# Transformer block: differential and top-k sparse attention, then squared-ReLU MLP

A Trainium2 kernel in Tile, and a series of changes to it. Each change is traced through the code, then its result is given.

The kernel normalizes 1024 tokens, projects them, runs a differential attention and a sparse attention over the 256 best-scored keys, adds the residual and finishes with a squared-ReLU MLP. Matrix products use operands split into a high and a low float32r part, and `PASSES` multiplies three of the four combinations into PSUM. The top-k threshold of each row is found bit by bit: `topk_round` tries a bit of a float32 pattern held as int32 in `vbits`, counts scores on VectorE and ScalarE, and keeps or undoes the bit. The MLP's up projection uses seven block products per tile; each step is queued by `do` with a time and a sequence number, which place the issue of loads, splits, `relu2` calls and stores. Tile derives the waits from the issued accesses, and pools with tags such as `big`, `wst` and `whl` share their slots among tiles.

## The inputs

The reference program's inputs, by name, type and shape:

~~~text
x: float32 [1, 1024, 1024]
w_in: float32 [1, 1024, 3656]
w_out: float32 [1, 1024, 1024]
w_up: float32 [1, 1024, 4096]
w_down: float32 [1, 4096, 1024]
g_pre_mix: float32 [1, 1024]
g_post_mix: float32 [1, 1024]
g_pre_mlp: float32 [1, 1024]
g_post_mlp: float32 [1, 1024]
g_diff_sub: float32 [1, 128]
lambda_q1: float32 [1, 64]
lambda_k1: float32 [1, 64]
lambda_q2: float32 [1, 64]
lambda_k2: float32 [1, 64]
~~~

## The kernel

This version passes the check below. Parts that the changes do not touch are left out, as marked.

~~~python
import math
from contextlib import ExitStack
from itertools import chain, cycle, repeat
import numpy as np
import concourse.bass as bass
import concourse.tile as tile
from concourse import mybir
from concourse.masks import make_identity
F32 = mybir.dt.float32
F32R = mybir.dt.float32r
BF16 = mybir.dt.bfloat16
I32 = mybir.dt.int32
AF = mybir.ActivationFunctionType
ALU = mybir.AluOpType
AX = mybir.AxisListType
PSUM = bass.MemoryType.PSUM
DRAM = bass.MemoryType.DRAM
P = 128
D = 1024
S = 1024
NB = S // P
KT = D // P
FF = 4096
HD = 64
NH = 8
NDH = 4
TOPK = 256
EPS = 1e-6
NEGBIG = -3.3e38
MASK = 2.0 ** 100
IDX_SCALE = (8 ** -0.5) * (64 ** -0.5)
LAM_INIT = 0.8 - 0.6 * math.exp(-0.3 * 0)
INV_FREQ = np.array(
# ... lines 34 to 38 left out
def bcast_rows(ap, n):
    return bass.AP(tensor=ap.tensor, offset=ap.offset, ap=[[0, P], [1, n]])
def hybrid_block(ctx, tc, a):
    nc = tc.nc
    V, A, G, T = nc.vector, nc.scalar, nc.gpsimd, nc.tensor
    ld = nc.sync
    dram = ctx.enter_context(tc.tile_pool(name="dram", bufs=1, space=DRAM))
    cst = ctx.enter_context(tc.tile_pool(name="cst", bufs=1, side="left"))
    wp = ctx.enter_context(tc.tile_pool(name="wp", bufs=3, side="left"))
    sm = ctx.enter_context(tc.tile_pool(name="sm", bufs=6, side="left"))
    ps = ctx.enter_context(tc.tile_pool(name="ps", bufs=1, space=PSUM))
    hs = ExitStack()
    hp = hs.enter_context(tc.tile_pool(name="hp", bufs=8, side="left"))
    ats = ExitStack()
    scp = ats.enter_context(tc.tile_pool(name="scp", bufs=1, side="right"))
    at = ats.enter_context(tc.tile_pool(name="at", bufs=1, side="right"))
    p1s = ExitStack()
    p1 = p1s.enter_context(tc.tile_pool(name="p1", bufs=1, side="right"))
    def psS(name):
        return ps.tile([P, 2, 512], F32, tag="s", bufs=2, name=name)
    def psM(name):
        return ps.tile([P, 512], F32, tag="mm", bufs=4, name=name)
    def scratch(name, shape):
        return dram.tile(shape, F32, name=name)
# ... lines 63 to 74 left out
    ident = cst.tile([P, P], F32, name="ident")
    make_identity(nc, ident)
    mhalf = cst.tile([P, 1], F32, name="mhalf")
    V.memset(mhalf, -0.5)
    gt = lambda name: wp.tile([P, D], F32, tag="g", bufs=1, name=name)
    def rstd_of(ss, n, r=None):
        m = sm.tile([P, 1], F32, name="rs_m")
        G.tensor_scalar(m, ss, 1.0 / n, EPS, op0=ALU.mult, op1=ALU.add)
        if r is None:
            r = sm.tile([P, 1], F32, name="rs_r")
        G.tensor_tensor(r, m, mhalf, op=ALU.pow)
        return r
    def hi_act(o, i):
        A.activation(o, i, AF.Copy)
    def cp(eng, o, i):
        if eng is A:
            A.activation(o, i, AF.Copy)
        elif eng is V:
            V.tensor_copy(o, i)
        else:
            G.tensor_scalar(o, i, 1.0, 1.0, op0=ALU.mult, op1=ALU.mult)
    hi_eng = chain([A, A], repeat(G))
    lo_eng = cycle([G, G, V])
    rope_eng = cycle([G, G, A])
    diff_eng = cycle([A, V])
    def hi_next(o, i):
        cp(next(hi_eng), o, i)
    def split_w(src, dst_hi, dst_lo, hi, lo_eng=V):
        st = wp.tile([P, D], F32, tag="wst", bufs=2, name="wst")
        ld.dma_start(st, src)
        hi(dst_hi, st)
        for c in range(0, D, 512):
            lo_eng.tensor_sub(dst_lo[:, c:c + 512], st[:, c:c + 512], dst_hi[:, c:c + 512].bitcast(F32))
    def load_w(src, hi, tag="whl", bufs=3, pool=None, lo_eng=V):
        w = (pool or wp).tile([P, 2, D], F32R, tag=tag, bufs=bufs, name="w_" + tag)
        split_w(src, w[:, 0, :], w[:, 1, :], hi, lo_eng)
        return w
    hT = [[hp.tile([P, 2, S], F32R, tag="big", name=f"hT{g}{p}") for p in range(2)] for g in range(4)]
    g_preT = cst.tile([P, KT], F32, name="g_preT")
    r_pre = cst.tile([P, NB], F32, name="r_pre")
    ones = at.tile([P, S], F32, tag="vt", bufs=3, name="ones")[:, :P]
    V.memset(ones, 1.0)
    cosT = p1.tile([P, S], F32, name="cosT")
    sinT = p1.tile([P, S], F32, name="sinT")
    def hTs(part, kt, t0, t1):
        return hT[kt // 2][part][:, kt % 2, t0:t1]
    PASSES = ((0, 0), (0, 1), (1, 0))
    def proj_T(w, t0, t1, m=P):
        p = psM("pj")
        wv = [w[:, i, :].rearrange("p (k c) -> p k c", k=KT) for i in range(2)]
# ... lines 125 to 131 left out
    def rope_mm(name):
        return p1.tile([P, 2, 512], F32, tag="rope", bufs=2, name=name)
    def rope_hl(name):
        return p1.tile([P, 2, 512], F32R, tag="hl", bufs=2, name=name)
    def pair_pieces(tile0, dst, scale, halves=((0, 512), (512, 1024))):
        lists = []
        for grp in range(2):
            pieces = []
            lists.append(pieces)
            box = {}
            def load(i, grp=grp, box=box):
                box.setdefault("w", []).append(load_w(a["wq"][tile0 + 2 * grp + i], hi_next, lo_eng=next(lo_eng)))
            def mul(o, p, t):
                if scale is None:
                    V.tensor_mul(o, p, t)
                else:
                    V.scalar_tensor_tensor(o, p, scale, t, op0=ALU.mult, op1=ALU.mult)
# ... lines 149 to 177 left out
    def v_split(vt, pv, tb):
        r = r_pre[:, tb:tb + 1]
        A.activation(vt[:, :, 0, :], pv, AF.Copy, scale=r)
        V.scalar_tensor_tensor(vt[:, :, 1, :], pv, r, vt[:, :, 0, :].bitcast(F32), op0=ALU.mult, op1=ALU.subtract)
    def v_pieces(chunk0, heads, dst, chunks=(0, 1)):
# ... lines 183 to 185 left out
        for c in chunks:
            pieces = []
            lists.append(pieces)
            box = {}
            def load(i, c=c, box=box):
                box.setdefault("w", []).append(load_w(a["wv"][chunk0 + c, i], hi_next, lo_eng=next(lo_eng)))
            def piece(q, c=c, box=box):
# ... lines 193 to 203 left out
                vt = p1.tile([P, 2 * nh, 2, dv], F32R, tag="hl", bufs=2, name="vt")
# ... lines 205 to 215 left out
        def __init__(self, pieces):
            self.p = pieces
            self.n = 0
            self.run = None
            self.loaded = set()
        def preload(self):
            self._load(2)
        def left(self):
            return sum(1 for k, _ in self.p[self.n:] if k == "mm")
        def _load(self, upto):
            for j in range(min(upto, len(self.p))):
                if self.p[j][0] == "load" and j not in self.loaded:
                    self.loaded.add(j)
                    self.p[j][1]()
# ... lines 230 to 243 left out
        def step(self):
            while self.part():
                pass
# ... lines 247 to 251 left out
    NK = HD + 8
    NV = 256 + NK
# ... lines 254 to 263 left out
    for kt in range(KT):
        if kt % 3 == 0:
            grp[kt // 3] = wp.tile([P, 2, D], F32R, tag="whl", bufs=3, name="wv0")
            wst = at.tile([P, D], F32, tag="kst", bufs=3, name="wst0")
        w = grp[kt // 3][:, :, (kt % 3) * NV:(kt % 3 + 1) * NV]
        ws = wst[:, (kt % 3) * NV:(kt % 3 + 1) * NV]
        xs = at.tile([P, S], F32, tag=("P", "pt")[kt % 2], bufs=3, name="xs")
# ... lines 271 to 290 left out
    csk = at.tile([P, NB, 2, HD], F32, tag="vt", bufs=3, name="csk")
    widx = cst.tile([P, NB, 8], F32, name="widx")
    mk_ = rope_mm("mmk").rearrange("p a (b c) -> p a b c", c=HD)
    def x_row(tb):
        xt = at.tile([P, D], F32, tag=("P", "pt")[tb % 2], bufs=3, name="xt")
# ... lines 296 to 298 left out
        junk = at.tile([P, D], BF16, tag="jk", bufs=1, name="junk")
        ss = sm.tile([P, 1], F32, name="ss")
        A.activation(junk, xt, AF.Square, accum_out=ss)
        rstd_of(ss, D, r_pre[:, tb:tb + 1])
    def v0_end(q):
        vt = p1.tile([P, 2, 2, 2, P], F32R, tag="hl", bufs=2, name="vt")
# ... lines 305 to 325 left out
    def r_half(t0):
        p = psM("pr")
        for j in range(4):
            rb = at.tile([P, P], F32, tag="ot", bufs=2, name="rb")
# ... lines 330 to 351 left out
    wsgn = cst.tile([P, NB, 8], F32, name="wsgn")
    wabs = cst.tile([P, NB, 8], F32, name="wabs")
    A.activation(wsgn, widx, AF.Sign)
    A.activation(wabs, widx, AF.Abs)
    tri = scp.tile([P, S], BF16, name="tri")
# ... lines 357 to 359 left out
    def seg(n):
        n = max(n, 256)
        return [(0, n)] if n <= 512 else [(0, n // 2), (n // 2, n)]
    def s_view(s, n):
        return s[:, 0, :n] if n <= 512 else s[:, :, :n // 2]
    def f_view(t, n):
        return t[:, :n] if n <= 512 else t[:, :n].rearrange("p (a b) -> p a b", a=2)
    for _ in range(10):
        dense.step()
    KI = []
    for part in range(2):
        t = at.tile([P, S], F32R, tag="kst", bufs=3, name=f"KI{part}")
# ... lines 372 to 374 left out
    TBS = ((3, 5, 6), (2, 4, 7))
    score = {}
    def idx_unit(i, ist, hook=None):
        n = (i + 1) * P
        Q = at.tile([P, NH, P], F32R, tag="pt", bufs=3, name="QI")
        ld.dma_start(Q.bitcast(F32), q_i_d[:, :, i * P:(i + 1) * P].rearrange("h c t -> c h t"))
        sc = scp.tile([P, n], F32, name=f"score{i}")
        score[i] = sc
        for h in range(NH):
# ... lines 384 to 387 left out
            r = at.tile([P, S], F32, tag="P", bufs=3, name="rl")
# ... lines 389 to 401 left out
    NT = len(TBS[0])
    ON_DVE = (0,)
    nvec, vbits = [], []
    for gr in range(2):
        nv = cst.tile([P, NT], F32, name=f"nvec{gr}")
        for j, i in enumerate(TBS[gr]):
            V.memset(nv[:, j:j + 1], (i + 1) * P - (1 if j in ON_DVE else 2) * TOPK + 0.5)
        nvec.append(nv)
        vbits.append(cst.tile([P, NT], I32, name=f"vbits{gr}"))
    cnt = lambda name: sm.tile([P, NT], F32, tag="cnt", bufs=4, name=name)
    junk_b = lambda: at.tile([P, S], BF16, tag="jk", bufs=1, name="jk")
    junk_d = lambda: at.tile([P, 512], BF16, tag="jkd", bufs=1, name="jkd")
    def count_dve(gr, op, thr):
        c = cnt("cn")
        for j, i in enumerate(TBS[gr]):
            n = (i + 1) * P
            V.tensor_scalar(junk_b()[:, :n], score[i], thr if isinstance(thr, float) else thr[:, j:j + 1], None,
                            op0=op, op1=ALU.add, accum_out=c[:, j:j + 1])
        return c
    def topk_start(gr):
        c = count_dve(gr, ALU.is_ge, 0.0)
        V.tensor_scalar(vbits[gr], c, TOPK - 0.5, -1.0, op0=ALU.is_lt, op1=ALU.mult)
    def topk_round(gr, b):
        v = vbits[gr]
        t = sm.tile([P, NT], I32, tag="tb", bufs=3, name="tbits")
        V.tensor_scalar(t, v, 1 << b, None, op0=ALU.bitwise_xor)
        f = cnt("f")
        for j, i in enumerate(TBS[gr]):
            n = (i + 1) * P
            if j in ON_DVE:
                V.tensor_scalar(junk_d()[:, :n], score[i], t[:, j:j + 1].bitcast(F32), None, op0=ALU.is_lt,
                                op1=ALU.add, accum_out=f[:, j:j + 1])
            else:
                A.activation(junk_b()[:, :n], score[i], AF.Sign, bias=t[:, j:j + 1].bitcast(F32), scale=-1.0,
                             accum_out=f[:, j:j + 1])
        m = sm.tile([P, NT], I32, tag="mi", bufs=2, name="mi")
        V.tensor_tensor(m, f, nvec[gr], op=ALU.is_le)
        V.scalar_tensor_tensor(v, m, b, v, op0=ALU.logical_shift_left, op1=ALU.bitwise_xor)
    def topk_end(gr):
        v = vbits[gr]
        d = sm.tile([P, NT], I32, tag="dd", bufs=2, name="dd")
        V.tensor_scalar(d, v, 0.0, -2.0, op0=ALU.is_lt, op1=ALU.mult)
        V.tensor_scalar(d, d, 1.0, None, op0=ALU.add)
        c2 = sm.tile([P, NT], I32, tag="c2", bufs=2, name="c2")
        V.tensor_tensor(c2, v, d, op=ALU.add)
        c = count_dve(gr, ALU.is_ge, c2.bitcast(F32))
        V.scalar_tensor_tensor(d, c, TOPK - 0.5, d, op0=ALU.is_ge, op1=ALU.mult)
        V.tensor_tensor(v, v, d, op=ALU.add)
    mk = {}
    def topk_mask1(gr, j):
# ... lines 452 to 454 left out
        se = at.tile([P, 2, S], BF16, tag="pt", bufs=3, name="te")
        s_, e_ = se[:, 0, :n], se[:, 1, :n]
        u_ = at.tile([P, S], F32, tag="pt", bufs=3, name="tu")[:, :n]
# ... lines 458 to 463 left out
        mk[i] = s_, e_, u_, f
    def topk_mask2(gr, j):
        i = TBS[gr][j]
        n = (i + 1) * P
        s_, e_, u_, f = mk[i]
        V.tensor_scalar(s_, s_, 0.0, MASK, op0=ALU.is_ge, op1=ALU.mult)
        V.scalar_tensor_tensor(u_, u_, f[:, 2:3], e_, op0=ALU.is_le, op1=ALU.mult)
        V.scalar_tensor_tensor(score[i], u_, -MASK, s_, op0=ALU.mult, op1=ALU.add)
    def seq(gr):
        r = [lambda: topk_start(gr)]
        r += [lambda b=b: topk_round(gr, b) for b in range(30, -1, -1)]
        r.append(lambda: topk_end(gr))
        for j in range(NT):
            r += [lambda j=j: topk_mask1(gr, j), lambda j=j: topk_mask2(gr, j)]
        return r
    seqs = [seq(0), seq(1)]
    nh_ = [0]
    def hook(inst):
        nh_[0] += 1
        if nh_[0] % 6 == 1:
            with tc.issue_after(inst.ins):
                seqs[0].pop(0)()
# ... lines 486 to 498 left out
    lam4 = cst.tile([P, 4, HD], F32, name="lam4")
    for j, nm in enumerate(("lambda_q1", "lambda_k1", "lambda_q2", "lambda_k2")):
        ld.dma_start(lam4[:, j, :], bcast_rows(a[nm], HD))
    ls = cst.tile([P, 4], F32, name="ls")
# ... lines 503 to 506 left out
    neglam = cst.tile([P, 1], F32, name="neglam")
    V.tensor_sub(neglam, ls[:, 3:4], ls[:, 2:3])
    V.tensor_scalar(neglam, neglam, -LAM_INIT, None, op0=ALU.add)
    g_sub = cst.tile([P, P], F32, name="g_sub")
# ... lines 511 to 521 left out
    def one_p():
        np_[0] += 1
        if np_[0] % 4 == 0:
            return gt("pg")
        return at.tile([P, S], F32, tag="P", bufs=3, name="p1")
    def two_p(wide):
        if wide:
            t = wp.tile([P, 2, S], F32, tag="whl", bufs=3, name="p2")
            return [t[:, 0, :], t[:, 1, :]]
        return [one_p() for m in range(2)]
    diff_kv = {}
    anchor = []
    def diff_load(h):
        ks = []
        for m in range(2):
            k = at.tile([P, S], F32R, tag="kst", bufs=3, name="Kd")
# ... lines 538 to 540 left out
        for b in range(2):
            t = at.tile([P, 4, 2 * P], F32R, tag="vt", bufs=3, name="Vd")
# ... lines 543 to 545 left out
    def diff_A(h, i, box):
# ... lines 547 to 550 left out
        Q = at.tile([P, 4, P], F32R, tag="qd", bufs=3, name="Qd")
# ... lines 552 to 554 left out
        st = sm.tile([P, 8], F32, tag="st", bufs=4, name="st")
# ... lines 556 to 564 left out
    def flush(n):
        while len(pvq) > n:
            pvq.pop(0)()
    def diff_groups(h, i, box):
        p, st, v = box["p"], box["st"], box["v"]
        for k0 in range(0, i + 1, 4):
# ... lines 571 to 575 left out
            hl = at.tile([P, 2, 512], F32R, tag="pt", bufs=3, name="pthl")
# ... lines 577 to 590 left out
    def diff_end(h, i, o, st):
        ot = at.tile([P, 2, P], F32, tag="ot", bufs=2, name="ot")
        A.activation(ot[:, 0, :], o[:, P:2 * P], AF.Copy, scale=st[:, 4:5])
        V.scalar_tensor_tensor(ot[:, 1, :], o[:, :P], st[:, 4:5], ot[:, 0, :], op0=ALU.mult, op1=ALU.add)
        ss = sm.tile([P, 1], F32, name="ssd")
# ... lines 596 to 603 left out
    def run_steps(share):
        nonlocal done_steps
        while done_steps < min(len(steps), share ** 0.9 * len(steps)):
            with tc.issue_after(anchor[-3].ins):
                steps[done_steps]()
            done_steps += 1
    LAG = 2
    LEAD = 2
# ... lines 612 to 634 left out
    p2 = p2s.enter_context(tc.tile_pool(name="p2", bufs=1, side="right"))
    mixA = [hp.tile([P, 2, 4, 2 * P], F32R, tag="big", name=f"mixA{g}") for g in range(4)]
    wo = {}
    def load_wo(half):
        wo[half] = [[hp.tile([P, 2, D], F32R, tag="big", name=f"wo{half}{p}{g}") for g in range(2)] for p in range(2)]
        for ct in range(4):
            split_w(a["wo"][half * 4 + ct], wo[half][0][ct // 2][:, ct % 2, :], wo[half][1][ct // 2][:, ct % 2, :], hi_act, (V, (V, G)[ct % 2])[half])
    dsa_kv = {}
    def dsa_load(h):
        k = at.tile([P, S], F32R, tag="kst", bufs=3, name="Ka")
        ld.dma_start(k.bitcast(F32), k_a_d[h])
        v = at.tile([P, NB, P], F32R, tag="vt", bufs=3, name="Va")
        ld.dma_start(v.bitcast(F32), v_a_d[h].rearrange("b p c -> p b c"))
        dsa_kv[h] = k, v
    def dsa_A(h, g, wide, box):
# ... lines 650 to 652 left out
        Q = at.tile([P, 2, 2 * P], F32R, tag="qd", bufs=3, name="Qa")
# ... lines 654 to 658 left out
        for q in range(2):
            i = 2 * g + q
            n = (i + 1) * P
            st = sm.tile([P, 4], F32, tag="st2", bufs=6, name="st2")
# ... lines 663 to 669 left out
    def dsa_groups(h, g, box):
        pp, v = box["pp"], box["v"]
        for g2 in range(g + 1):
# ... lines 673 to 675 left out
            hl = pool.tile([P, 2, 512], F32R, tag="pt", bufs=2 if pool is p2 else 3, name="ptahl")
# ... lines 677 to 701 left out
    def dsa_end(h, g, o):
        ot = at.tile([P, 256], F32, tag="ot", bufs=2, name="ota")
# ... lines 704 to 709 left out
    def outB_load(tb):
        m = p2.tile([P, 512], F32, tag="mb", bufs=2, name="mb")
# ... lines 712 to 715 left out
        hl = p2.tile([P, 2, 512], F32R, tag="mbhl", bufs=2, name="mbhl")
# ... lines 717 to 721 left out
    LEAD = 3
    LAG = 3
    ng = 0
    def outB_all():
        hl = outB_load(0)
        for tb in range(NB):
            for ch in range(2):
# ... lines 729 to 737 left out
                yt = p2.tile([P, 512], F32, tag="yt", bufs=2, name="yt")
# ... lines 739 to 745 left out
    filler = outB_all()
    total = sum(2 * (2 * g + 1) * 2 + (g + 1) * 8 for _, g in units)
    due = 0.0
    def fill(c):
        nonlocal due
        if ng < 1:
            return
        due += c / total * 192
        while due >= 1:
            due -= 1
            if next(filler, "end") == "end":
                due = -1e9
    def sc_step(gen, nn, q):
        if next(gen, "end") != "end":
            fill(2 * (2 * units[nn][1] + q + 0.5))
    for n in range(len(units) + LEAD):
# ... lines 762 to 787 left out
    def do(t, fn, *args):
        todo.append((t, len(todo), fn, args))
    MM = 0.229
    ms = ExitStack()
    mp = ms.enter_context(tc.tile_pool(name="mp", bufs=1, side="right"))
    sp = ms.enter_context(tc.tile_pool(name="sp", bufs=1, side="right"))
    mys = ExitStack()
    my = mys.enter_context(tc.tile_pool(name="my", bufs=1, side="right"))
    late = {}
    BUFS = {"mp": 5, "hp": 8, "mp2": 4, "dn": 1}
    pool_of = lambda k: {"mp": mp, "hp": hp, **late}[k]
    def big(k, shape, name, dt=F32R):
        return pool_of(k).tile(shape, dt, tag="big", bufs=BUFS[k], name=name)
    H = {}
    def h_tiles(name, k):
        H[name] = [big(k, [P, 4, 512], f"H{name}{p}") for p in range(2)]
    h_tiles("B11", "mp")
    h_tiles("B21", "mp")
    H["B22"] = [mp.tile([P, 4, 512], F32R, tag="ul", bufs=1, name="HB220"), big("mp", [P, 4, 512], "HB221")]
    NP = FF // P // 2
    NCH = NP // 2
    nr = [0]
    def raw(src):
        nr[0] += 1
        pool, bufs = (wp, 2) if nr[0] % 3 else (sp, 1)
        t = pool.tile([P, D], F32, tag="wst", bufs=bufs, name="wst")
        ld.dma_start(t, src)
        return t
    def hi_of(w, src):
        A.activation(w[:, 0], src, AF.Copy)
    def lo_of(w, src):
        V.tensor_sub(w[:, 1], src, w[:, 0].bitcast(F32))
    def split_at(th, tl, box, k, make, src):
        def f():
            box[k] = make()
            hi_of(box[k], src())
        do(th, f)
        do(tl, lambda: lo_of(box[k], src()))
    wbox = [{} for _ in range(NP)]
    whl = lambda: wp.tile([P, 2, D], F32R, tag="whl", bufs=3, name="w_up")
    def up_weights(p, t):
        b = wbox[p]
        do(t["ra"], lambda: b.update(ra=raw(a["wu"][2 * p])))
        do(t["rb"], lambda: b.update(rb=raw(a["wu"][2 * p + 1])))
        def s_tile():
            if p == 0:
                b["s"] = my.tile([P, 4, 512], F32, tag="su", bufs=1, name="su0")
            else:
                b["s"] = big("hp", [P, 4, 512], "su", F32)
        s = lambda i: b["s"][:, i, :]
        ra = lambda i: b["ra"][:, i * 512:(i + 1) * 512]
        rb = lambda i: b["rb"][:, i * 512:(i + 1) * 512]
        do(t["s"], s_tile)
        do(t["s"], lambda: V.tensor_add(s(2), rb(0), rb(1)))
        do(t["s"] + 0.01, lambda: V.tensor_sub(s(1), ra(0), rb(0)))
        do(t["s"] + 0.02, lambda: V.tensor_sub(s(0), s(2), ra(0)))
        do(t.get("s4", t["s"] + 0.03), lambda: V.tensor_sub(s(3), ra(1), s(0)))
        split_at(*t["w1"], b, "w1", whl, lambda: b["ra"])
        split_at(*t["w2"], b, "w2", whl, lambda: b["s"][:, 0:2, :].rearrange("p a b -> p (a b)"))
        split_at(*t["w3"], b, "w3", whl, lambda: b["s"][:, 2:4, :].rearrange("p a b -> p (a b)"))
        split_at(*t["w4"], b, "w4", lambda: wp.tile([P, 2, 512], F32R, tag="g", bufs=1, name="w_a22"), lambda: rb(1))
    WHERE = {"A11": ("w1", 0), "A12": ("w1", 1), "S2": ("w2", 0), "S3": ("w2", 1),
             "S1": ("w3", 0), "S4": ("w3", 1), "A22": ("w4", 0)}
    def up_mm(o, p, l, h, first, last):
        k, i = WHERE[l]
        w = wbox[p][k][:, :, i * 512:(i + 1) * 512].rearrange("p l (k c) -> p l k c", k=4)
        for kt in range(4):
            for j, (pw, ph) in enumerate(PASSES):
                T.matmul(o, w[:, pw, kt, :], H[h][ph][:, kt, :], start=(first and kt == 0 and j == 0),
                         stop=(last and kt == 3 and j == 2), skip_group_check=True)
    g_post = gt("g_post")
    g_mlp = my.tile([P, D], F32, tag="g_mlp", bufs=1, name="g_mlp")
    ld.dma_start(g_post, bcast_rows(a["g_post_mix"], D))
    do(-1.5, lambda: ld.dma_start(g_mlp, bcast_rows(a["g_pre_mlp"], D)))
    junk = lambda name: my.tile([P, D], BF16, tag="r", bufs=1, name=name)
    M = 7.6
    E = 7 * M + 24 * MM
# ... lines 865 to 867 left out
    def block(pos, i):
# ... lines 869 to 871 left out
        def load_y():
            if pos < 2:
                if pos == 0:
                    y01.append(wp.tile([P, 2, D], F32, tag="whl", bufs=3, name="y01"))
                b["y"] = y01[0][:, pos, :]
            else:
                b["y"] = my.tile([P, D], F32, tag="y", bufs=4, name="y")
            ld.dma_start(b["y"], yb_d[row, :])
            b["ss"] = sm.tile([P, 2], F32, name="ss2")
        def load_x():
            b["x"] = my.tile([P, D], F32, tag="x", bufs=2, name="xt2")
            ld.dma_start(b["x"], a["x"][row, :])
        def mm(ch):
            b["p", ch] = psM("ya")
            for ct in range(4):
                for j, (pm, pw) in enumerate(PASSES):
                    T.matmul(b["p", ch], mixA[q][:, pm, ct, half * P:(half + 1) * P],
                             wo[0][pw][ct // 2][:, ct % 2, ch * 512:(ch + 1) * 512],
                             start=(ct == 0 and j == 0), stop=(ct == 3 and j == 2))
        cs = lambda ch: slice(ch * 512, (ch + 1) * 512)
        def add(ch):
            V.tensor_add(b["y"][:, cs(ch)], b["p", ch], b["y"][:, cs(ch)])
        def square(ch):
            A.activation(junk("jk3")[:, :512], b["y"][:, cs(ch)], AF.Square, accum_out=b["ss"][:, ch:ch + 1])
        def rs1():
            sq = sm.tile([P, 1], F32, name="sq2")
            G.tensor_add(sq, b["ss"][:, 0:1], b["ss"][:, 1:2])
            b["r1"] = rstd_of(sq, D)
        def rs2():
            b["r2"] = rstd_of(b["ss3"], D)
        def square2():
            b["ss3"] = sm.tile([P, 1], F32, name="ss3")
            A.activation(junk("jk4"), b["x"], AF.Square, accum_out=b["ss3"])
        def add_x():
            V.tensor_add(b["x"], b["x"], b["y"])
            ld.dma_start(x1_d[row, :], b["x"])
        def tr():
            for k in range(2):
                b["t", k] = psM("tr")
                for j in range(4):
                    T.transpose(b["t", k][:, j * P:(j + 1) * P], b["y"][:, k * 512 + j * P:k * 512 + (j + 1) * P], ident)
        fin = pos > NB - 4
        do(t - 3 if pos > 1 else -9 + 0.1 * pos, load_y)
        do(t + 1 if pos else -2, load_x)
        for ch in range(2):
            do(t + ch * 2.8, mm, ch)
            do((t + 3.5, t + 5.6)[ch], add, ch)
            do((t + 4.2, t + 6.3)[ch], square, ch)
        do(t + 7.2, rs1)
        do(t + 8.6, lambda: V.scalar_tensor_tensor(b["y"], b["y"], b["r1"], g_post, op0=ALU.mult, op1=ALU.mult))
        do(t + 9.9, add_x)
        do(t + 11.1, square2)
        do(t + 12.4, rs2)
        do(t + 13.8, lambda: V.scalar_tensor_tensor(b["y"], b["x"], b["r2"], g_mlp, op0=ALU.mult, op1=ALU.mult))
        tt = t + (15.2 if fin else 20.7)
        do(tt, tr)
        cols = slice(q * P, (q + 1) * P)
        ps4 = lambda k: b["t", k].rearrange("p (k t) -> p k t", k=4)
        e = tt + 1
        def keep():
            bb[q] = my.tile([P, 2, 512], F32, tag="bb", bufs=2, name="bb")
        def t_tile():
            t4[q] = big("hp", [P, 4, 512], f"t4{q}", F32)
# ... lines 935 to 940 left out
        else:
            T1, T2, T3, T4 = (lambda j=j: t4[q][:, j, :] for j in range(4))
            end = pos == NB - 1
            do(e, t_tile)
            do(e + (0.1 if fin else 0.9), lambda: V.tensor_sub(T1(), b["t", 0], bb[q][:, 0, :]))
            do(e + (0.7 if fin else 1.0), lambda: V.tensor_sub(T2(), b["t", 1], T1()))
            do(e + 0.8, lambda: A.activation(H["B22"][0][:, :, cols], ps4(1), AF.Copy))
            do(e + (2.0 if fin else 4.0), lambda: V.tensor_sub(T3(), T2(), bb[q][:, 0, :]))
            do(e + (3.3 if end else (2.6 if fin else 4.1)), lambda: V.tensor_sub(T4(), bb[q][:, 1, :], T2()))
            do(e + (6.8 if end else (3.2 if fin else 4.2)), lambda: V.tensor_sub(H["B22"][1][:, :, cols], ps4(1), H["B22"][0][:, :, cols].bitcast(F32)))
    for pos, i in enumerate((0, 1, 2, 3, 6, 4, 5, 7)):
        block(pos, i)
    def t_split(nm, q, th, tl):
        j = int(nm[1]) - 1
        cols = slice(q * P, (q + 1) * P)
        v = lambda: t4[q][:, j, :].rearrange("p (k t) -> p k t", k=4)
        do(th, lambda: A.activation(H[nm][0][:, :, cols], v(), AF.Copy))
        do(tl, lambda: V.tensor_sub(H[nm][1][:, :, cols], v(), H[nm][0][:, :, cols].bitcast(F32)))
# ... lines 959 to 969 left out
    for p in range(NP):
        for k in ("P1", "P6", "P7", "P5", "P2", "P4", "P3"):
            if (p, k) not in start:
                start[p, k] = t
                t += 12 * MM
    D0 = t
    end = {k: v + 12 * MM for k, v in start.items()}
    OPEN = E + 14.3
    ups = ExitStack()
    def open_up():
        mys.close()
        late["mp2"] = ms.enter_context(tc.tile_pool(name="mp2", bufs=1, side="right"))
        late["up"] = ups.enter_context(tc.tile_pool(name="up", bufs=1, side="right"))
        h_tiles("T1", "mp2")
        h_tiles("T4", "mp2")
    do(OPEN, open_up)
    for q in range(4):
        t_split("T1", q, OPEN + 0.3 + 0.6 * q, OPEN + 0.8 + 0.6 * q)
        t_split("T4", q, OPEN + 3.7 + 0.6 * q, OPEN + 4.4 + 0.6 * q)
    ubox = [{} for _ in range(NP)]
    def relu2(d, s):
        A.activation(d, s, AF.Relu)
        A.activation(d, d, AF.Square)
    def mlp_up(p):
        b = ubox[p]
        plain = p // 2 == NCH - 1
        evt = lambda nm: late["up"].tile([P, 512], F32, tag=nm, bufs=1, name=nm)
        def prod(k, o, l, h, first, last):
            do(start[p, k], lambda: up_mm(b[o], p, l, h, first, last))
        def ab():
            ab_ = psS("pab")
            b["a"], b["b"] = ab_[:, 0, :], ab_[:, 1, :]
        def c():
            b["c"] = psM("pc")
        def d():
            b["d"] = psM("pd")
# ... lines 1006 to 1015 left out
        def u1():
            b["u1"] = late["up"].tile([P, 2, 512], F32, tag="u1", bufs=1, name="u1")
        def u2():
            b["u2"] = late["up"].tile([P, 2, 512], F32, tag="u2", bufs=1, name="u2")
        a11, a12 = (lambda i=i: b["u1"][:, i, :] for i in range(2))
        a22, a21 = (lambda i=i: b["u2"][:, i, :] for i in range(2))
        def e1():
            b["e1"] = sp.tile([P, 512], F32, tag="e1", bufs=2, name="e1")
            A.activation(b["e1"], b["a"], AF.Copy)
        def e2():
            b["e2"] = evt("e2")
            V.tensor_add(b["e2"], b["b"], b["e1"])
        def e3():
            b["e3"] = evt("e3")
            V.tensor_add(b["e3"], b["c"], b["e2"])
        do(end[p, "P1"] + 0.01, e1)
        do(end[p, "P6"] + 0.02, e2)
        do(end[p, "P7"] + 0.02, e3)
        do(end[p, "P5"], u2)
        do(end[p, "P5"] + 0.02, lambda: V.tensor_add(a22(), b["d"], b["e3"]))
        do(end[p, "P5"] + 0.7, lambda: relu2(a22(), a22()))
        t11 = max(end[p, "P2"] + 1.05, OPEN + 0.1 if p == 0 else end[p - 1, "P3"] + 3.5)
        do(t11, u1)
        do(t11 + 0.01, lambda: relu2(a11(), b["a"]))
        do(end[p, "P3"] + 0.02, lambda: V.tensor_add(a21(), b["d"], b["e2"]))
        do(end[p, "P3"] + 1.2, lambda: relu2(a21(), a21()))
        do(end[p, "P4"] + 0.02, lambda: V.tensor_add(a12(), b["c"], b["e2"]))
        do(end[p, "P4"] + 0.65, lambda: relu2(a12(), a12()))
        z = end[p, "P3"]
        def store(src, g, th, tl):
            def hi():
                n = src().shape[1]
                b["st", g] = big("hp", [P, 4, n, 2, P], "stg")
                A.activation(b["st", g][:, :, :, 0, :], src().rearrange("p c (q t) -> p q c t", q=4), AF.Copy)
            def lo():
                st, n = b["st", g], src().shape[1]
                V.tensor_sub(st[:, :, :, 1, :], src().rearrange("p c (q t) -> p q c t", q=4), st[:, :, :, 0, :].bitcast(F32))
                for q in range(4):
                    ld.dma_start(u_d[p // 2, q, :, p % 2, g:g + n], st[:, q].bitcast(F32))
            do(th, hi)
            do(tl, lo)
        s = lambda i: b["sd"][:, i, :]
        if plain:
            store(lambda: b["u1"], 0, z - 0.85, z + 0.6)
            store(lambda: b["u2"], 2, z + 2.3, z + 3.4)
        else:
            store(lambda: b["u1"], 0, z - 0.85, z + 0.6)
            store(lambda: b["u2"][:, 0:1, :], 6, z - 3.0, z - 2.1)
            def sd():
                b["sd"] = big("hp", [P, 4, 512], "sd", F32)
                V.tensor_add(s(0), a21(), a22())
            do(z + 2.9, sd)
            do(z + 3.0, lambda: V.tensor_sub(s(1), s(0), a11()))
            do(z + 3.1, lambda: V.tensor_sub(s(2), a11(), a21()))
            do(z + 3.2, lambda: V.tensor_sub(s(3), a12(), s(1)))
            store(lambda: b["sd"][:, 0:2, :], 2, z + 4.2, z + 5.3)
            store(lambda: b["sd"][:, 2:4, :], 4, z + 5.3, z + 6.5)
    for p in range(NP):
        mlp_up(p)
    t0 = lambda p: start[p, "P1"]
    up_weights(0, {"ra": -4, "rb": -3.9, "s": 11.9, "w1": (12.0, 15.2), "w2": (15.3, 18.8),
                   "w3": (end[0, "P2"] + 0.1, end[0, "P2"] + 0.9), "w4": (E + 4.5, E + 9.8)})
    up_weights(1, {"ra": 2, "rb": 24.0, "w1": (4 * M + 4.9, 4 * M + 7), "s": U0 + 7.6, "w2": (U0 + 9.5, U0 + 10.3),
                   "w3": (U0 + 10.8, U0 + 11.6), "w4": (U0 + 13.8, U0 + 14.4)})
    up_weights(2, {"ra": U0 - 5, "rb": U0 + 9, "s": U0 + 16.5, "w1": (U0 + 17.5, U0 + 18.4), "w2": (U0 + 19.3, U0 + 20.5),
                   "w3": (U0 + 24.8, U0 + 26), "w4": (U0 + 27.6, U0 + 28.5)})
    for p in range(3, NP):
        b = t0(p - 1)
        up_weights(p, {"ra": b - 11, "rb": b - 3, "s": b + 8.9, "s4": b + 11.7, "w2": (b + 10.8, b + 12.2), "w1": (b + 13.76, b + 14.8),
                       "w3": (b + 19.3, b + 21.0), "w4": (b + 26.3, b + 27.6) if p < NP - 1 else (b + 21.6, b + 22.2)})
    UN = 42 * MM
    dbase = lambda c: D0 + 4 * UN * c
    yq, yu = [], []
    def close_up():
        ups.close()
        late["dn"] = ms.enter_context(tc.tile_pool(name="dn", bufs=1, side="right"))
    do(D0 + 3.5, close_up)
    def y_tiles():
        yu.append(big("mp2", [P, 4, 512], "yu", F32))
        for q in range(4):
            yq.append(big("mp" if q == 3 else "mp2", [P, 4, 512], f"yq{q}", F32))
    do(D0 + 0.5, y_tiles)
    LEFT = {"A11": 0, "A12": 1, "S1": 2, "S2": 3, "S3": 4, "S4": 5, "A22": 6}
    rbox = [[{}, {}] for _ in range(NCH)]
    PLACE = {"y": ("hp", "hp"), "x": ("hp", "hp"), "z": ("mp", "mp")}, {"y": ("hp", "hp"), "x": ("dn", "mp"), "z": ("hp", "hp")}
    half = lambda w, i: w[:, :, i * 512:(i + 1) * 512]
    def down_weights(c, times):
        for j in range(2):
            b, tm = rbox[c][j], times[j]
            f = 4 * c + 2 * j
            def both(b=b, f=f):
                t = big("hp", [P, 2, D], "wst2", F32)
                for i, nm in enumerate(("ra", "rb")):
                    b[nm] = t[:, i, :]
                    ld.dma_start(b[nm], a["wd"][f + i])
            if "r" in tm:
                do(tm["r"], both)
            else:
                do(tm["ra"], lambda b=b, f=f: b.update(ra=raw(a["wd"][f])))
                do(tm["rb"], lambda b=b, f=f: b.update(rb=raw(a["wd"][f + 1])))
            def b11(j=j, b=b):
                if j == 0:
                    rbox[c][0]["b11"] = big("mp", [P, 2, 2, 512], "wd_b")
                b["b"] = rbox[c][0]["b11"][:, j]
                hi_of(b["b"], b["ra"][:, :512])
            do(tm["b"][0], b11)
            do(tm["b"][1], lambda b=b: lo_of(b["b"], b["ra"][:, :512]))
            lo_, hi_ = slice(0, 512), slice(512, D)
            def t13(b=b):
                V.tensor_sub(b["ra"][:, lo_], b["ra"][:, hi_], b["ra"][:, lo_])
                V.tensor_sub(b["ra"][:, hi_], b["rb"][:, hi_], b["ra"][:, hi_])
            def t24(b=b):
                V.tensor_sub(b["rb"][:, hi_], b["rb"][:, hi_], b["ra"][:, lo_])
                V.tensor_sub(b["rb"][:, lo_], b["rb"][:, lo_], b["rb"][:, hi_])
            mk = lambda k, j=j: (lambda: big(PLACE[c % 2][k][j], [P, 2, D], "wd_" + k))
            split_at(*tm["x"], b, "wx", mk("x"), lambda b=b: b["rb"])
            do(tm["t13"], t13)
            do(tm["t24"], t24)
            split_at(*tm["y"], b, "wy", mk("y"), lambda b=b: b["ra"])
            split_at(*tm["z"], b, "wz", mk("z"), lambda b=b: b["rb"])
    def right_of(c, j, r):
        b = rbox[c][j]
        if r == "B11":
            return b["b"]
        k, i = {"T1": ("wy", 0), "T3": ("wy", 1), "B21": ("wx", 0), "B22": ("wx", 1), "T4": ("wz", 0), "T2": ("wz", 1)}[r]
        return half(b[k], i)
    nu = [0]
    def down_left(box, c, q, n):
        box["l"] = []
        for j in range(2):
            nu[0] += 1
            pool, tag, bufs = (wp, "whl", 3) if nu[0] % 4 else (mp, "ul", 1)
            t = pool.tile([P, n, 2, P], F32R, tag=tag, bufs=bufs, name="ul")
            ld.dma_start(t.bitcast(F32), u_d[c, q, :, j, :n])
            box["l"].append(t)
    def down_mm(o, left, l, right, first, last):
        for j in range(2):
            for i, (pl, pr) in enumerate(PASSES):
                T.matmul(o, left[j][:, l, pl, :], right[j][:, pr, :],
                         start=(first and j == 0 and i == 0), stop=(last and j == 1 and i == 2), skip_group_check=True)
    t15 = t0(NP - 1)
    def left_time(n):
        if n == 0:
            return t15 + 13.8
        if n == 1:
            return t15 + 16.6
        return D0 + UN * (n - 1) + 0.05
    def unit(c, q):
# ... lines 1164 to 1166 left out
        def banks():
            ab = psS("qab")
            b.update(a=ab[:, 0, :], b=ab[:, 1, :], c=psM("qc"), d=psM("qd"))
        do(t, banks)
        y1, y5, y3, y4_ = (lambda i=i: yq[q][:, i, :] for i in range(4))
        y2 = lambda: yu[0][:, q, :]
        def mm(k, o, l, r, first, last):
            do(t + 6 * MM * k, lambda: down_mm(b[o], b["l"], LEFT[l], [right_of(c, j, r) for j in range(2)], first, last))
        def add(k, y, o, new=True):
            def f():
                if c == 0 and new:
                    A.activation(y(), b[o], AF.Copy)
                else:
                    V.tensor_add(y(), b[o], y())
            do(t + 6 * MM * (k + 1) + 0.02, f)
        mm(0, "a", "A11", "B11", True, False)
        add(0, y2, "a")
        mm(1, "c", "S3", "T3", True, False)
        add(1, y4_, "c")
        mm(2, "d", "S1", "T1", True, False)
        add(2, y4_, "d", False)
        mm(3, "a", "A12", "B21", False, True)
        add(3, y1, "a")
        mm(4, "b", "S2", "T2", True, True)
        add(4, y2, "b", False)
        mm(5, "c", "A22", "T4", False, True)
        add(5, y3, "c")
        mm(6, "d", "S4", "B22", False, True)
        add(6, y5, "d")
        if c == NCH - 2:
            do(t + UN + 1.5, lambda: V.tensor_add(yq[q][:, 1:4, :], yq[q][:, 1:4, :], y2()[:, None, :].to_broadcast([P, 3, 512])))
    for c in range(NCH - 1):
        for q in range(4):
            unit(c, q)
    def shift(b, t):
        return {k: tuple(b + x for x in v) if isinstance(v, tuple) else b + v for k, v in t.items()}
    down_weights(0, [
        shift(t15, {"ra": -11, "rb": -3, "b": (3.0, 4.0), "t13": 4.4, "y": (5.6, 6.6), "x": (9.0, 10.5), "t24": 12.9, "z": (14.1, 15.3)}),
        shift(t15, {"r": -10, "b": (3.5, 4.1), "t13": 6.0, "y": (8.0, 9.4), "x": (10.1, 11.7), "t24": 14.0, "z": (15.3, 16.3)})])
    for c in range(1, NCH - 1):
        t1 = {"ra": -2.4, "rb": 10.8, "b": (14, 14.7), "t13": 15.4, "y": (17, 18)}
        if c % 2:
            t1.update(x=(30.4, 31.4), t24=32.6, z=(33.8, 34.8))
        else:
            t1.update(x=(19.5, 20.5), t24=21.8, z=(30.4, 31.4))
        down_weights(c, [
            shift(dbase(c - 1), {"ra": -24.5 if c > 1 else -11, "rb": -4.2 if c == 1 else (-15 if c % 2 else -4.2), "b": (3, 3.7), "t13": 4.4, "x": (5.6, 6.6),
                                 "t24": 7.8, "y": (9, 10), "z": (11.5, 12.5)}),
            shift(dbase(c - 1), t1)])
    b = dbase(NCH - 2)
    last = [[{}, {}], [{}, {}]]
    for n in range(4):
        j, i = n // 2, n % 2
        f = 4 * (NCH - 1) + n
        bx = last[j][i]
        do((b - 24.5, b - 4.2, b - 2.4, b + 10)[n], lambda bx=bx, f=f: bx.update(r=raw(a["wd"][f])))
        split_at(b + 4 + 6 * n, b + 5 + 6 * n, bx, "w", lambda i=i, j=j: big("hp", [P, 2, D], "wd_p"), lambda bx=bx: bx["r"])
    gf = {}
    def load_gf():
        gf["g"] = gt("g_fin")
        ld.dma_start(gf["g"], bcast_rows(a["g_post_mlp"], D))
    do(D0 + 9, load_gf)
    L0 = dbase(NCH - 1)
    SUM = 12 * MM
    def last_unit(q):
        t, b = L0 + 4 * SUM * q, {}
        do(L0 - UN + 0.05 if q == 0 else (L0 + 0.05 if q == 1 else t - 4 * SUM + 0.05), down_left, b, NCH - 1, q, 4)
        def banks():
            ab = psS("qab")
            b["o"] = ab[:, 0, :], ab[:, 1, :], psM("qc"), psM("qd")
        do(t, banks)
        for hb, (l1, l2) in enumerate(((0, 1), (3, 2))):
            row = slice((2 * q + hb) * P, (2 * q + hb + 1) * P)
            x = {}
            y = lambda hb=hb: yq[q][:, 2 * hb:2 * hb + 2, :]
            def load(x=x, row=row):
                x["x"] = wp.tile([P, D], F32, tag="wst", bufs=2, name="x1t")
                ld.dma_start(x["x"], x1_d[row, :])
                x["ss"] = sm.tile([P, 2], F32, name="ss4")
            tb = t + 2 * SUM * hb
            do(tb - 1.9, load)
            for ch in range(2):
                tc_ = tb + SUM * ch
                def mm(ch=ch, hb=hb, l1=l1, l2=l2):
                    o = b["o"][2 * hb + ch]
                    right = lambda i: [last[j][i]["w"][:, :, ch * 512:(ch + 1) * 512] for j in range(2)]
                    down_mm(o, b["l"], l1, right(0), True, False)
                    down_mm(o, b["l"], l2, right(1), False, True)
# ... lines 1255 to 1257 left out
                def sq(ch=ch, x=x, y=y):
                    jk = sp.tile([P, 512], F32, tag="e1", bufs=2, name="jk5")
                    A.activation(jk, y()[:, ch, :], AF.Square, accum_out=x["ss"][:, ch:ch + 1])
                do(e + 0.7, sq)
                do(e + 1.5, lambda ch=ch, y=y: V.tensor_mul(y()[:, ch, :], y()[:, ch, :], gf["g"][:, ch * 512:(ch + 1) * 512]))
            def rs(x=x):
                s = sm.tile([P, 1], F32, name="sq")
                G.tensor_add(s, x["ss"][:, 0:1], x["ss"][:, 1:2])
                x["r"] = rstd_of(s, D)
            do(e + 1.6, rs)
            def out(ch, x=x, y=y, row=row):
                cs = slice(ch * 512, (ch + 1) * 512)
                V.scalar_tensor_tensor(y()[:, ch, :], y()[:, ch, :], x["r"], x["x"][:, cs], op0=ALU.mult, op1=ALU.add)
                ld.dma_start(a["out"][row, cs], y()[:, ch, :])
            do(e + 2.77, out, 0)
            do(e + 2.78, out, 1)
# ... lines 1274 to 1280 left out
def _layouts(inp):
# ... lines 1282 to 1297 left out
    tab = lambda fn: np.ascontiguousarray(np.tile(fn(ang.astype(np.float64)).astype(np.float32).T, (4, 1)))
# ... lines 1299 to 1318 left out
def build(arrays):
    import concourse.bacc as bacc
    nc = bacc.Bacc("TRN2", target_bir_lowering=False, num_devices=1)
    aps = {k: nc.dram_tensor(f"in_{k}", v.shape, F32, kind="ExternalInput").ap() for k, v in arrays.items()}
    aps["out"] = nc.dram_tensor("out_0", (S, D), F32, kind="ExternalOutput").ap()
# ... lines 1324 to 1326 left out
def kernel(**inputs):
    from concourse.bass_utils import run_bass_kernel_spmd
    arrays = _layouts(inputs)
    nc = build(arrays)
    r = run_bass_kernel_spmd(nc, [{f"in_{k}": v for k, v in arrays.items()}], core_ids=[0])
    return r.results[0]["out_0"].reshape(1, S, D)
~~~

## The check

Each version is built for the chip and then run in the instruction-level simulator with its race detector on. The run must end, and the outputs must be finite and agree with the reference within bounds. A version can fail by a data race (a PSUM bank conflict among them), a semaphore race, a deadlock, NaN or inf, wrong values, a read of memory that it has not written, or a refusal by the build. The simulator fills memory that was never written with NaN and refuses most reads of bytes that still belong to an earlier tile. Tile gives a tile its slot at its first write; tiles of one tag take their slots in the order in which the code first writes them, while other ready work may be reordered; a deadlock over slots is found when the kernel is built.

## Change 1, to the kernel above

~~~diff
--- before.py
+++ after.py
@@ -408,6 +408,7 @@
             V.memset(nv[:, j:j + 1], (i + 1) * P - (1 if j in ON_DVE else 2) * TOPK + 0.5)
         nvec.append(nv)
         vbits.append(cst.tile([P, NT], I32, name=f"vbits{gr}"))
+    TOP = 30
     cnt = lambda name: sm.tile([P, NT], F32, tag="cnt", bufs=4, name=name)
     junk_b = lambda: at.tile([P, S], BF16, tag="jk", bufs=1, name="jk")
     junk_d = lambda: at.tile([P, 512], BF16, tag="jkd", bufs=1, name="jkd")
@@ -421,10 +422,9 @@
     def topk_start(gr):
         c = count_dve(gr, ALU.is_ge, 0.0)
         V.tensor_scalar(vbits[gr], c, TOPK - 0.5, -1.0, op0=ALU.is_lt, op1=ALU.mult)
+        V.tensor_scalar(vbits[gr], vbits[gr], 1 << TOP, None, op0=ALU.bitwise_xor)
     def topk_round(gr, b):
-        v = vbits[gr]
-        t = sm.tile([P, NT], I32, tag="tb", bufs=3, name="tbits")
-        V.tensor_scalar(t, v, 1 << b, None, op0=ALU.bitwise_xor)
+        t = vbits[gr]
         f = cnt("f")
         for j, i in enumerate(TBS[gr]):
             n = (i + 1) * P
@@ -434,9 +434,10 @@
             else:
                 A.activation(junk_b()[:, :n], score[i], AF.Sign, bias=t[:, j:j + 1].bitcast(F32), scale=-1.0,
                              accum_out=f[:, j:j + 1])
+        G.tensor_sub(f, f, nvec[gr])
         m = sm.tile([P, NT], I32, tag="mi", bufs=2, name="mi")
-        V.tensor_tensor(m, f, nvec[gr], op=ALU.is_le)
-        V.scalar_tensor_tensor(v, m, b, v, op0=ALU.logical_shift_left, op1=ALU.bitwise_xor)
+        G.tensor_scalar(m, f, 0.0, float(1 << b), op0=ALU.is_gt, op1=ALU.mult)
+        V.scalar_tensor_tensor(t, m, (1 << b) >> 1, t, op0=ALU.bitwise_xor, op1=ALU.bitwise_xor)
     def topk_end(gr):
         v = vbits[gr]
         d = sm.tile([P, NT], I32, tag="dd", bufs=2, name="dd")
~~~

The change keeps the trial threshold of the top-k bit search in `vbits` itself, and moves the compare that decides each bit to GpSimd. Two things are to be checked: whether `vbits` holds the decided bits with only the next trial bit flipped after each `topk_round`, and none after round 0, and whether `m` holds exactly `1 << b` or 0 as the complement of the old `is_le` test.

`topk_start` leaves 0 or -1 in `vbits` and then xors `1 << TOP`, bit 30, and `seq` runs the rounds for b = 30 down to 0. In round b, `t` is therefore the decided bits with bit b flipped, the pattern that `tbits` held before. The closing op xors `t` with `m` and `(1 << b) >> 1`. With `m` 0 the flip stays; with `m` equal to `1 << b` it is undone; the other term flips bit b-1. At b = 0 that term is 0, so `topk_end` reads decided bits only. The Trainium skill's page on DVE scalar operands states that XOR is exact on the 32-bit lane.

`f` is an integer, a count on VectorE for j = 0 and a sum of signs on ScalarE for j = 1 and 2, while `nvec` ends in .5. Both are small enough for exact float32, so `f` minus `nvec` is never 0 and `is_gt` 0.0 is the complement of `is_le`. The 1 or 0 is multiplied by `float(1 << b)`, a power of two up to 2^30, exact in float32 and in int32 `m`. Tile orders the counts, the two GpSimd ops and the xor through `f`, `m` and `t`.

Verdict: it passes the check.

Result: the version passed the check.

## Change 2, to the kernel above

~~~diff
--- before.py
+++ after.py
@@ -434,9 +434,10 @@
             else:
                 A.activation(junk_b()[:, :n], score[i], AF.Sign, bias=t[:, j:j + 1].bitcast(F32), scale=-1.0,
                              accum_out=f[:, j:j + 1])
+        G.tensor_sub(f, f, nvec[gr])
         m = sm.tile([P, NT], I32, tag="mi", bufs=2, name="mi")
-        V.tensor_tensor(m, f, nvec[gr], op=ALU.is_le)
-        V.scalar_tensor_tensor(v, m, b, v, op0=ALU.logical_shift_left, op1=ALU.bitwise_xor)
+        G.tensor_scalar(m, f, 0.0, float(1 << b), op0=ALU.is_gt, op1=ALU.mult)
+        V.scalar_tensor_tensor(t, m, (1 << b) >> 1, t, op0=ALU.bitwise_xor, op1=ALU.bitwise_xor)
     def topk_end(gr):
         v = vbits[gr]
         d = sm.tile([P, NT], I32, tag="dd", bufs=2, name="dd")
~~~

The change moves the compare in `topk_round` to GpSimd and replaces the closing shift-and-xor with a double xor on `t`. Two things are to be checked: whether the int32 tile `m` receives exactly `1 << b` where the trial bit must be undone and 0 elsewhere, and whether each round's decision reaches the `vbits` tile that the next round and `topk_end` read.

`f` holds integers and `nvec` half-integers, so the GpSimd difference is never 0. `is_gt` then yields 1 exactly where `is_le` gave 0, and the product with `float(1 << b)` is a power of two no larger than 2^30, which int32 `m` holds exactly. The first place holds.

`topk_round` still sets `v = vbits[gr]` and builds `t`, a new `tbits` tile, as `v` xor `1 << b`. The closing op now writes `t`, and no line of the round writes `v`. The decision dies with that tile, and the next round starts from the unchanged `v`, which `topk_start` made -1 for a row with fewer than 256 non-negative scores.

For such a row, rounds 30 to 23 each clear one exponent bit of 0xFFFFFFFF, so the threshold is finite. Round 22 gives 0xFFBFFFFF: the exponent is all ones and the mantissa is not zero. `t[:, j:j+1].bitcast(F32)` then hands NaN to the counting ops. `topk_end` would also read an undecided `v`, but it runs after all 31 rounds.

Verdict: it produces NaN or inf.

Result: the version produced NaN or inf.

~~~text
NonfiniteError: tbits_2515 has 76 nan elements, 59.375%
~~~

## Change 3, to the kernel above

~~~diff
--- before.py
+++ after.py
@@ -750,7 +750,7 @@
         nonlocal due
         if ng < 1:
             return
-        due += c / total * 192
+        due += c / total * 192 / 0.88
         while due >= 1:
             due -= 1
             if next(filler, "end") == "end":
@@ -905,8 +905,8 @@
         def add_x():
             V.tensor_add(b["x"], b["x"], b["y"])
             ld.dma_start(x1_d[row, :], b["x"])
-        def tr():
-            for k in range(2):
+        def tr(ks):
+            for k in ks:
                 b["t", k] = psM("tr")
                 for j in range(4):
                     T.transpose(b["t", k][:, j * P:(j + 1) * P], b["y"][:, k * 512 + j * P:k * 512 + (j + 1) * P], ident)
@@ -922,9 +922,16 @@
         do(t + 9.9, add_x)
         do(t + 11.1, square2)
         do(t + 12.4, rs2)
-        do(t + 13.8, lambda: V.scalar_tensor_tensor(b["y"], b["x"], b["r2"], g_mlp, op0=ALU.mult, op1=ALU.mult))
+        def normed(c):
+            V.scalar_tensor_tensor(b["y"][:, c], b["x"][:, c], b["r2"], g_mlp[:, c], op0=ALU.mult, op1=ALU.mult)
         tt = t + (15.2 if fin else 20.7)
-        do(tt, tr)
+        if pos < NB - 1:
+            do(t + 13.8, normed, slice(0, D))
+            do(tt, tr, (0, 1))
+        else:
+            for k in range(2):
+                do(t + 13.8 + 0.65 * k, normed, cs(k))
+                do(tt - 0.6 + 0.6 * k, tr, (k,))
         cols = slice(q * P, (q + 1) * P)
         ps4 = lambda k: b["t", k].rearrange("p (k t) -> p k t", k=4)
         e = tt + 1
@@ -944,7 +951,7 @@
             do(e, t_tile)
             do(e + (0.1 if fin else 0.9), lambda: V.tensor_sub(T1(), b["t", 0], bb[q][:, 0, :]))
             do(e + (0.7 if fin else 1.0), lambda: V.tensor_sub(T2(), b["t", 1], T1()))
-            do(e + 0.8, lambda: A.activation(H["B22"][0][:, :, cols], ps4(1), AF.Copy))
+            do(e + (1.9 if end else 0.8), lambda: A.activation(H["B22"][0][:, :, cols], ps4(1), AF.Copy))
             do(e + (2.0 if fin else 4.0), lambda: V.tensor_sub(T3(), T2(), bb[q][:, 0, :]))
             do(e + (3.3 if end else (2.6 if fin else 4.1)), lambda: V.tensor_sub(T4(), bb[q][:, 1, :], T2()))
             do(e + (6.8 if end else (3.2 if fin else 4.2)), lambda: V.tensor_sub(H["B22"][1][:, :, cols], ps4(1), H["B22"][0][:, :, cols].bitcast(F32)))
@@ -1034,13 +1041,14 @@
         do(end[p, "P5"], u2)
         do(end[p, "P5"] + 0.02, lambda: V.tensor_add(a22(), b["d"], b["e3"]))
         do(end[p, "P5"] + 0.7, lambda: relu2(a22(), a22()))
-        t11 = max(end[p, "P2"] + 1.05, OPEN + 0.1 if p == 0 else end[p - 1, "P3"] + 3.5)
+        t11 = max(end[p, "P2"] + 1.05, OPEN + 6.2 if p == 0 else end[p - 1, "P3"] + 3.5)
         do(t11, u1)
         do(t11 + 0.01, lambda: relu2(a11(), b["a"]))
         do(end[p, "P3"] + 0.02, lambda: V.tensor_add(a21(), b["d"], b["e2"]))
-        do(end[p, "P3"] + 1.2, lambda: relu2(a21(), a21()))
+        final = p == NP - 1
+        do(end[p, "P3"] + (2.9 if final else 1.2), lambda: relu2(a21(), a21()))
         do(end[p, "P4"] + 0.02, lambda: V.tensor_add(a12(), b["c"], b["e2"]))
-        do(end[p, "P4"] + 0.65, lambda: relu2(a12(), a12()))
+        do(end[p, "P4"] + (4.2 if final else 0.65), lambda: relu2(a12(), a12()))
         z = end[p, "P3"]
         def store(src, g, th, tl):
             def hi():
@@ -1089,7 +1097,7 @@
     def close_up():
         ups.close()
         late["dn"] = ms.enter_context(tc.tile_pool(name="dn", bufs=1, side="right"))
-    do(D0 + 3.5, close_up)
+    do(D0 + 5.5, close_up)
     def y_tiles():
         yu.append(big("mp2", [P, 4, 512], "yu", F32))
         for q in range(4):
@@ -1201,8 +1209,8 @@
     def shift(b, t):
         return {k: tuple(b + x for x in v) if isinstance(v, tuple) else b + v for k, v in t.items()}
     down_weights(0, [
-        shift(t15, {"ra": -11, "rb": -3, "b": (3.0, 4.0), "t13": 4.4, "y": (5.6, 6.6), "x": (9.0, 10.5), "t24": 12.9, "z": (14.1, 15.3)}),
-        shift(t15, {"r": -10, "b": (3.5, 4.1), "t13": 6.0, "y": (8.0, 9.4), "x": (10.1, 11.7), "t24": 14.0, "z": (15.3, 16.3)})])
+        shift(t15, {"ra": -11, "rb": -3, "b": (3.0, 4.0), "t13": 4.4, "y": (5.6, 6.6), "x": (9.0, 10.5), "t24": 12.9, "z": (14.1, 17.3)}),
+        shift(t15, {"r": -10, "b": (3.5, 4.1), "t13": 6.0, "y": (8.0, 9.4), "x": (10.1, 11.7), "t24": 14.0, "z": (15.3, 20.6)})])
     for c in range(1, NCH - 1):
         t1 = {"ra": -2.4, "rb": 10.8, "b": (14, 14.7), "t13": 15.4, "y": (17, 18)}
         if c % 2:
@@ -1233,7 +1241,7 @@
         do(L0 - UN + 0.05 if q == 0 else (L0 + 0.05 if q == 1 else t - 4 * SUM + 0.05), down_left, b, NCH - 1, q, 4)
         def banks():
             ab = psS("qab")
-            b["o"] = ab[:, 0, :], ab[:, 1, :], psM("qc"), psM("qd")
+            b["o"] = ab[:, 0, :], psM("qc"), ab[:, 1, :], psM("qd")
         do(t, banks)
         for hb, (l1, l2) in enumerate(((0, 1), (3, 2))):
             row = slice((2 * q + hb) * P, (2 * q + hb + 1) * P)
@@ -1261,9 +1269,13 @@
                 do(e + 0.7, sq)
                 do(e + 1.5, lambda ch=ch, y=y: V.tensor_mul(y()[:, ch, :], y()[:, ch, :], gf["g"][:, ch * 512:(ch + 1) * 512]))
             def rs(x=x):
-                s = sm.tile([P, 1], F32, name="sq")
-                G.tensor_add(s, x["ss"][:, 0:1], x["ss"][:, 1:2])
-                x["r"] = rstd_of(s, D)
+                x["r"] = sm.tile([P, 1], F32, name="rs_r")
+                G.tensor_scalar(x["m"][:, 1:2], x["ss"][:, 1:2], 1.0 / D, x["m"][:, 0:1], op0=ALU.mult, op1=ALU.add)
+                G.tensor_tensor(x["r"], x["m"][:, 1:2], mhalf, op=ALU.pow)
+            def rs0(x=x):
+                x["m"] = sm.tile([P, 2], F32, name="rs_2")
+                G.tensor_scalar(x["m"][:, 0:1], x["ss"][:, 0:1], 1.0 / D, EPS, op0=ALU.mult, op1=ALU.add)
+            do(e - SUM + 1.6, rs0)
             do(e + 1.6, rs)
             def out(ch, x=x, y=y, row=row):
                 cs = slice(ch * 512, (ch + 1) * 512)
~~~

The change retimes the filler, the last block's transposes, the `relu2` calls, `close_up` and some weight splits, reorders the last units' PSUM banks, and splits the final `rs`. Two things are to be checked: whether `close_up` comes after the last access to an `up` tile and before the first `dn` tile, and whether each `relu2` precedes the `store` that reads its part of `u1` or `u2`.

The product loop ends with `P3` of tile 15, so `z` of that tile equals `D0`. Its last access to an `up` tile is the low split of `u2` at z + 3.4; the moved `relu2` calls lie earlier, at z + 2.9 for `a21` and at z - 12 * MM + 4.2 = z + 1.45 for `a12`. `close_up` is at D0 + 5.5, and the first `dn` tile is `wx` of chunk 1, j = 0, at D0 + 5.6. This place holds.

Tile 15 is both `final` and `plain`, since 15 // 2 is 7. The `tensor_add` into `a12` stands at z - 2.73. The store of `u1` takes its high part at z - 0.85, then at z + 0.6 takes the low part and issues the DMAs to `u_d`. `relu2(a12(), a12())` follows at z + 1.45. High plus low of `a12` is thus the raw sum, neither clipped nor squared.

`last_unit` multiplies panels 0 and 1, `a11` and `a12`, into every row block with `hb` 0, so those rows of the output are wrong. `a21` is also split across its `relu2`, high at z + 2.3 and low at z + 3.4. That fault comes later and is milder: the low part absorbs the difference, and, rounding apart, only the low-by-low product is lost.

Verdict: it gives wrong values.

Result: the version gave wrong values.

~~~text
output 0 (1, 1024, 1024): relative error 1.195e-01 (under 2e-2 is asked for); farthest at (0, 125, 796): -14.425577163696289 for 10.161966323852539
~~~
